# A change to a kernel

A Trainium2 kernel in Tile. Each change is traced through the code before it is run; then its result is given, and at the end why.

## The inputs

From the reference program:

~~~python
D_MODEL = 2048
BATCH = 1
SEQ = 256
DEPTH = 1
DEC_BATCH = 8
DEC_SEQ = 1
PAST_LEN = 2048
PAGE_SIZE = 128
A_CHUNK = 128
A_GROUP_DIM = 128
A_GROUPS = D_MODEL // A_GROUP_DIM
D_A = A_GROUPS * A_GROUP_DIM
B_HEADS = 16
B_HEAD_DIM = 128
D_B = B_HEADS * B_HEAD_DIM
CONV_W = 4
DELTA_CHUNK = 64
D_FF = 4 * D_MODEL
D_IN = 2 * D_A + 4 * D_B + 2 * B_HEADS + 2 * D_MODEL
ALPHA = (2.0 * DEPTH) ** 0.25
BETA_INIT = (8.0 * DEPTH) ** -0.25
LN_EPS = 1e-5
RMS_EPS = 1e-6
kernel_name = "hybrid_gmlp_gated_deltanet_deepnorm_step"
_first_inputs = setup_inputs
_narrow_inputs = setup_inputs
~~~

## The kernel

This version passes the check below. Parts that the changes do not touch are left out, as marked.

~~~python
from contextlib import ExitStack
import concourse.bass as bass
import concourse.tile as tile
from concourse import mybir
from concourse._compat import with_exitstack
F32 = mybir.dt.float32
F32R = mybir.dt.float32r
AF = mybir.ActivationFunctionType
ALU = mybir.AluOpType
PSUM = bass.MemoryType.PSUM
DRAM = bass.MemoryType.DRAM
P = 128
DM = 2048
KT = 16
TP = 256
TS = 8
T = TP + TS
H = 16
HG = 4
NG = 4
ALPHA = 2.0 ** 0.25
LN_EPS = 1e-5
# ... lines 23 to 29 stand in the diff
ONV = (5, 10, 14, 15)
# ... lines 31 to 41 stand in the diff
LEAD = 4
BIGB = 6
EB = 8
A_TABLE = 1300.0
# ... lines 46 to 51 stand in the diff
C_L1G = 224
C_L1B = 240
C_L2G = 256
C_L2B = 272
C_ON = 288
NCOL = 289
def stream_plan():
    plan = [("ba", 0)]
    def group(g):
        return [(s, 4 * g + j) for s in ("q", "k", "v") for j in range(HG)]
    for part in ORDER.split():
        kind, _, cut = part.partition(":")
        if kind[0] == "g" and kind[1].isdigit():
            plan += group(int(kind[1]))
        else:
            lo, hi = (int(c) for c in cut.split("-")) if cut else (0, 16)
# ... lines 68 to 73 left out
def hybrid_step(ctx: ExitStack, tc: tile.TileContext, I, O):
    nc = tc.nc
    V, S, G_, PE = nc.vector, nc.scalar, nc.gpsimd, nc.tensor
    plan = stream_plan()
    NB = len(plan)
    NH = 2 * NB
    const = ctx.enter_context(tc.tile_pool(name="const", bufs=1))
    bigp = ctx.enter_context(tc.tile_pool(name="big", bufs=BIGB))
    rawp = ctx.enter_context(tc.tile_pool(name="raw", bufs=RAW))
# ... lines 83 to 85 left out
    smp = ctx.enter_context(tc.tile_pool(name="sm", bufs=SMB))
    cvp = ctx.enter_context(tc.tile_pool(name="cv", bufs=CVB))
    psm = ctx.enter_context(tc.tile_pool(name="psm", bufs=PSM, space=PSUM))
# ... lines 89 to 95 left out
    dram = ctx.enter_context(tc.tile_pool(name="dram", bufs=1, space=DRAM))
# ... lines 97 to 102 left out
    def qt(name, shape, dt=F32):
        return pools["q"].tile(list(shape), dt, tag="q", name=nm(name))
    def dt_(name, shape):
        return pools["d"].tile(list(shape), F32, tag="d", name=nm(name))
    def spt(name, shape, dt=F32):
        return pools["s"].tile(list(shape), dt, tag=name, name=nm(name))
    def sm(name, shape, dt=F32):
        return smp.tile(list(shape), dt, tag="sm", name=nm(name))
    def et(name, shape=(P, T), dt=F32):
        return ep.tile(list(shape), dt, tag="e", name=nm(name))
    banks = [0]
    def axf(n=1):
        banks[0] -= n
    def ax(shape):
        banks[0] += 1
        return psa.tile(list(shape), F32, tag="ax", name=nm("ax"))
    def st_tile():
        return pss.tile([P, T], F32, tag="st", name=nm("st"))
    clk = {"p": 0.0, "v": 0.0, "a": 0.0, "y": 0.0, "g": 0.0, "d": 0.0}
    rdy = {}
    cur = [{"t": 0.0}]
# ... lines 124 to 127 left out
        return n
    def est(e, cost, out, ins, after=0.0):
        t = max(clk[e], after)
        for x in ins:
            if not isinstance(x, float):
                t = max(t, rdy.get(x.tensor.name, 0.0))
        clk[e] = t + cost
# ... lines 135 to 147 stand in the diff
    table = [None]
    TABLED = (AF.Silu, AF.Gelu, AF.Exp, AF.Sqrt, AF.Sigmoid)
    def act_cost(out, func, plain):
        c = 95 + 0.85 * free(out) + (0 if plain else 140)
        if func in TABLED and func != table[0]:
            table[0] = func
            c += A_TABLE
        return c
    def act(out, in_, func, scale=1.0, bias=None, after=0.0):
        plain = isinstance(scale, float) and bias is None
        est("a", act_cost(out, func, plain), out, [in_], after)
        if bias is None:
            S.activation(out=out, in_=in_, func=func, scale=scale)
        else:
            S.activation(out=out, in_=in_, func=func, scale=scale, bias=bias)
    def act_sum(out, in_, func, total):
        est("a", act_cost(out, func, True) + 60.0, out, [in_])
        rdy[total.tensor.name] = rdy[out.tensor.name]
        S.activation(out=out, in_=in_, func=func, accum_out=total)
    def scp(out, in_):
        est("a", act_cost(out, AF.Copy, True), out, [in_])
        S.copy(out=out, in_=in_)
    def vcp(out, in_):
        est("v", 70 + 0.52 * free(out), out, [in_])
        V.tensor_copy(out=out, in_=in_)
    def tt(out, a, b, op, after=0.0):
        est("v", 70 + 1.04 * free(out), out, [a, b], after)
        V.tensor_tensor(out=out, in0=a, in1=b, op=op)
    def ts(out, a, s1, s2, op0, op1=None):
        est("v", 70 + 1.04 * free(out), out, [a])
        if op1 is None:
            V.tensor_scalar(out=out, in0=a, scalar1=s1, scalar2=None, op0=op0)
        else:
            V.tensor_scalar(out=out, in0=a, scalar1=s1, scalar2=s2, op0=op0, op1=op1)
    def stt(out, a, s, b, op0, op1):
        est("v", 130 + 1.04 * free(out), out, [a, b])
        V.scalar_tensor_tensor(out=out, in0=a, scalar=s, in1=b, op0=op0, op1=op1)
    def recip(out, in_):
        est("v", 6.5 * free(out), out, [in_])
        V.reciprocal(out=out, in_=in_)
    def mm(out, lhsT, rhs, start, stop):
        n = free(rhs)
        est("p", max(n * (1.67 if rhs.dtype == F32 else 0.42), 214 if rhs.dtype == F32 else 107), out, [lhsT, rhs])
        PE.matmul(out=out, lhsT=lhsT, rhs=rhs, start=start, stop=stop)
    def tr(out, in_, idt):
        est("p", 109, out, [in_])
        PE.transpose(out, in_, idt)
    def bc_mid(ap, n):
        p, t = ap.shape
        return ap.unsqueeze(1).to_broadcast([p, n, t])
    def rsqrt(out, a, shape, scale=1.0):
        for _ in rsqrt_steps(out, a, shape, scale):
            pass
    def rsqrt_steps(out, a, shape, scale=1.0):
# ... lines 202 to 207 left out
        stt(t, a, -0.5, r, ALU.mult, ALU.mult)
        tt(t, t, r, ALU.mult)
        if isinstance(scale, float) and scale == 1.0:
            stt(out, t, 1.5, r, ALU.add, ALU.mult)
        else:
            ts(t, t, 1.5, scale, ALU.add, ALU.mult)
            tt(out, t, r, ALU.mult)
    cst = const.tile([P, P], F32, name="cst")
    ident = cst
    cols = const.tile([P, NCOL], F32, name="cols")
    ones = const.tile([P, P], F32, name="ones")
    selz = const.tile([P, 255], F32R, name="selz")
    sc8 = const.tile([8, 1], F32, name="sc8")
# ... lines 221 to 227 stand in the diff
    QKP = const.tile([P, 3, P], F32, name="QKP")
    ACC = const.tile([P, 2, P], F32, name="ACC")
    ebt = const.tile([P, 6], F32, name="ebt")
    VS = QKV[:, 2]
    MSV = const.tile([P, KT, TS], F32, name="MSV")
    w00 = const.tile([P, H], F32, name="w00")
    bs0 = const.tile([P, H], F32, name="bs0")
    wcv = cols[:, 0:192].rearrange("p (s h t) -> p s h t", s=3, h=16)
    def col(base, m):
        return cols[:, base + m:base + m + 1]
    d_gc = dram.tile([H, T], F32, name="d_gc")
    d_eg = dram.tile([H, T], F32, name="d_eg")
# ... lines 240 to 246 stand in the diff
    d_sga = dram.tile([KT, P, T], F32, name="d_sga")
    d_sg = dram.tile([KT, P, T], F32, name="d_sg")
    d_z = dram.tile([KT, P, T], F32, name="d_z")
    d_mac = dram.tile([KT, P, T], F32, name="d_mac")
    raw, whi, wlo = {}, {}, {}
    def dma_w(j):
# ... lines 253 to 255 left out
        raw[j] = rawp.tile([P, 8, P], F32, tag="raw", name="raw%d" % j)
        dma("y", out=raw[j], in_=I["wt"][b, :, 8 * h:8 * h + 8, :], after=lo_end.get(j - RAW, 0.0))
    def hi_w(j):
        if j >= NH:
            return
        whi[j] = whp.tile([P, 8, P], F32R, tag="hi", name="hi%d" % j)
# ... lines 262 to 265 left out
        wlo[j] = wlp.tile([P, 8, P], F32R, tag="lo", name="lo%d" % j)
        tt(wlo[j], raw.pop(j), whi[j].bitcast(F32), ALU.subtract, after=pe_end.get(j - LEAD, 0.0))
# ... lines 268 to 271 left out
    def mms(j):
# ... lines 273 to 276 left out
            ps_of[b] = psm.tile([P, T + 2], F32, tag="mm", name="mm%d" % b)
        ps = ps_of[b][:, 0:xh.shape[2]]
        hi, lo = whi.pop(j), wlo.pop(j)
        est("p", 24 * 113.0, ps, [hi, lo])
        pe_end[j] = clk["p"]
        for kk in range(8):
# ... lines 283 to 288 left out
    slot = [0]
# ... lines 290 to 308 left out
    def step(keep):
        for lane in lanes.values():
            n = 0
            while lane and n < 8 and free_now() and lane[0][2]["t"] <= clk["p"] - SLACK and has_banks(lane, keep):
                n += 1
                if advance(lane) == "wait":
                    break
    def require(name):
        while name not in done:
            own = [ln for ln in lanes.values() if any(c[0] == name for c in ln)]
            if own and has_banks(own[0], 0) and advance(own[0]) != "wait":
# ... lines 320 to 329 left out
    def queue(lane, name, gen):
        lanes[lane].append((name, gen, {"t": 0.0, "need": 0}))
    def wait_for(*names):
        while not all(n in done for n in names):
            yield "wait"
# ... lines 335 to 338 left out
    def ba_chain(ps):
# ... lines 340 to 342 left out
        sl = slice(32, 48)
# ... lines 344 to 371 left out
        V.memset(t[sl, 128:129], 0.0)
        V.memset(t[sl, 256:T], 0.0)
        yield
        V.tensor_tensor_scan(out=RW[sl, :], data0=t[sl, :], data1=rl[sl, :], initial=0.0, op0=ALU.mult, op1=ALU.add)
# ... lines 376 to 379 left out
        pc = ax([P, 2, 48])
        for c in range(2):
            tr(pc[:, c, :], RW[0:48, c * P:(c + 1) * P], ident[0:48, 0:48])
        for i, src in enumerate((z[sl, TP:T], RW[0:16, TP:T])):
            dma("g", out=d_es[i].rearrange("(h b) -> h b", b=TS), in_=src)
        yield
# ... lines 386 to 392 stand in the diff
        act(EGC, gc, AF.Exp)
# ... lines 394 to 400 stand in the diff
        axf()
        act(KDC, KDC, AF.Exp)
        yield
    def lnv_chain():
        va = ten["va"]
        acc = ten["vacc"]
        st = st_tile()
        mm(out=st, lhsT=ones, rhs=acc, start=True, stop=True)
        yield
        mu = qt("mu", (P, T))
        act(mu, st, AF.Copy, scale=1.0 / DM)
        ten.pop("vacc")
        yield
        s2 = qt("s2", (P, 2, T))
# ... lines 415 to 428 left out
        mm(out=st, lhsT=ones, rhs=s2[:, 0, :], start=True, stop=True)
# ... lines 430 to 443 left out
        for i in range(4):
# ... lines 445 to 455 left out
            for c in range(2):
                ps = ax([P, 4, P])
                for m in range(4):
                    tr(ps[:, m, :], va[:, 4 * i + m, c * P:(c + 1) * P], ident)
                pend.append((ps, c, i))
            yield
        flush()
        dma("g", out=O["v_s"], in_=vsa)
        tt(MSV, vsa, w00.unsqueeze(2).to_broadcast([P, H, TS]), ALU.mult)
        tt(MSV, MSV, bs0.unsqueeze(2).to_broadcast([P, H, TS]), ALU.add)
        ten.pop("va")
        yield
# ... lines 468 to 473 stand in the diff
        hs = slice(h0, h0 + HG)
        X = G[:, 12:16, :]
        tail = ten.pop("tail%d" % g)
        sc = qt("scs", (P, 3, HG, 3, TS))
        dma("y", out=sc, in_=I["sconv"][:, :, hs, :, :])
        dma("g", out=O["tails"][:, :, hs, :], in_=tail)
        yield
        sa = sm("sa", (P, 3, HG, TS))
        sb = sm("sb", (P, 3, HG, TS))
        def wv(t):
            return wcv[:, :, hs, t].unsqueeze(3).to_broadcast([P, 3, HG, TS])
        tt(sa, sc[:, :, :, 0, :], wv(0), ALU.mult)
        for t in (1, 2):
            tt(sb, sc[:, :, :, t, :], wv(t), ALU.mult)
            tt(sa, sa, sb, ALU.add)
# ... lines 489 to 495 stand in the diff
        for i in range(6):
            if i >= 2:
                hi, lo = hl.pop(i - 2)[1:]
                for e in range(2):
                    r_ = 2 * (i - 2) + e
                    z = selz[:, 127 - r_:255 - r_]
                    mm(out=st, lhsT=z, rhs=hi[:, e, :], start=(r_ == 0), stop=False)
                    mm(out=st, lhsT=z, rhs=lo[:, e, :], start=False, stop=(r_ == 7))
            if 1 <= i < 5:
                sq, hi, _ = hl[i - 1]
                lo = qt("sql", (P, 2, T), F32R)
                tt(lo, sq, hi.bitcast(F32), ALU.subtract)
                hl[i - 1] = (sq, hi, lo)
            if i < 4:
                vv = G[:, 2 * i:2 * i + 2, :]
                sq = X[:, 2 * (i % 2):2 * (i % 2) + 2, :]
                hi = qt("sqh", (P, 2, T), F32R)
# ... lines 513 to 517 left out
        ts(a, st[0:8, :], RMS_EPS, None, ALU.add)
        r = et("r", (8, T))
        yield from rsqrt_steps(r, a, (8, T), scale=sc8)
# ... lines 521 to 523 left out
        dma("y", out=X, in_=d_r[g, 4:8, :].partition_broadcast(P))
        yield
        yield
        tt(G[:, 4:8, :], G[:, 4:8, :], X, ALU.mult)
        yield
        dma("y", out=X, in_=d_r[g, 0:4, :].partition_broadcast(P))
        scp(out=QKV[:, 1, hs, :], in_=G[:, 4:8, TP:T])
        yield
# ... lines 532 to 566 stand in the diff
            yield
        for c in range(2):
# ... lines 569 to 575 stand in the diff
                dma("y", out=nd[c, a].rearrange("h j i -> j h i"), in_=Pm[c][s_, :, s_])
        for c in range(2):
            yield 2
# ... lines 579 to 600 stand in the diff
        axf()
        yield
        for h in range(HG):
            act(kd[:, 1, h, :], pk[1][:, h, :], AF.Copy, scale=KDC[:, 1, h0 + h:h0 + h + 1])
# ... lines 605 to 697 stand in the diff
            mm(out=ps1[:, h, :], lhsT=kd[:, 0, h, :], rhs=vn[:, h, :], start=True, stop=True)
        for h in range(HG):
# ... lines 700 to 706 stand in the diff
        for h in range(HG):
# ... lines 708 to 722 stand in the diff
            mm(out=po[:, h, :], lhsT=qd[:, h, :], rhs=s1[:, h, :], start=True, stop=False)
            mm(out=po[:, h, :], lhsT=Am[1][:, h, :], rhs=vn[:, h, :], start=False, stop=True)
# ... lines 725 to 731 stand in the diff
        dma("g", out=O["ssm_p"][hs].rearrange("h k v -> k h v"), in_=s1)
        yield
# ... lines 734 to 740 stand in the diff
        r = et("or", (P, 2, HG))
# ... lines 742 to 753 stand in the diff
            axf()
            dma("g", out=d_o[hs, :, c * P:(c + 1) * P].rearrange("h p t -> p h t"), in_=kd[:, c])
            yield
    def load_state(i, pool, bufs):
        t = pool.tile([P, SK, P], F32, tag="s", bufs=bufs, name=nm("Ss"))
        dma("y", out=t, in_=I["ssm"][:, SK * i:SK * i + SK, :], track=False)
        return t
# ... lines 761 to 766 stand in the diff
            tr(pt[:, i, :], QKV[:, i].rearrange("p h b -> p (h b)"), ident)
        yield
        act(QKP, pt, AF.Copy)
        axf()
        yield
        yield
        yield
        for k in range(P):
            i, kk = divmod(k, SK)
            for a in range(2):
                if k == 0:
                    ts(ACC[:, a], st[i][:, kk], QKP[:, a, k:k + 1], None, ALU.mult)
                else:
# ... lines 780 to 789 stand in the diff
        ts(ne, e, -1.0, None, ALU.mult)
        act_sum(tmp, tmp, AF.Copy, kq)
        ts(ACC[:, 0], ACC[:, 0], e, None, ALU.mult)
        stt(ACC[:, 1], ACC[:, 1], ne, QKP[:, 2], ALU.mult, ALU.add)
        yield
        tt(kq, kq, be, ALU.mult)
        stt(ACC[:, 0], ACC[:, 1], kq, ACC[:, 0], ALU.mult, ALU.add)
        ts(ACC[:, 1], ACC[:, 1], be, None, ALU.mult)
        yield
        act_sum(tmp, ACC[:, 0], AF.Square, ss)
        yield
        ts(ss, ss, 1.0 / P, RMS_EPS, ALU.mult, ALU.add)
        yield from rsqrt_steps(rr, ss, (P, 1))
        ts(ACC[:, 0], ACC[:, 0], rr, None, ALU.mult)
        yield 1
        po = ax([P, P])
        tr(po, ACC[:, 0], ident)
        yield
        act(VS.rearrange("p h b -> p (h b)"), po, AF.Copy)
        axf()
        yield
# ... lines 811 to 871 stand in the diff
    def ln_begin(r):
        st = st_tile()
        mm(out=st, lhsT=ones, rhs=r[:, 0, :], start=True, stop=True)
        c = ft("lc", (P, T))
        act(c, st, AF.Copy, scale=1.0 / P)
        ln["c"] = c
        ln["s1"] = ft("ls1", (P, T))
        ln["s2"] = ft("ls2", (P, T))
    def ln_sub(r, m):
        tt(r[:, m, :], r[:, m, :], ln["c"], ALU.subtract)
    def ln_sq(r, m):
        if m == 0:
            act(ln["s2"], r[:, 0, :], AF.Square)
# ... lines 885 to 897 left out
        mm(out=p1, lhsT=ones, rhs=s1, start=True, stop=True)
        p2 = ax([P, T])
        mm(out=p2, lhsT=ones, rhs=s2, start=True, stop=True)
        md = ft("md", (P, T))
        act(md, p1, AF.Copy, scale=1.0 / DM)
        t = ft("lt", (P, T))
        act(t, p1, AF.Square, scale=1.0 / DM)
# ... lines 905 to 909 left out
        rsqrt(rs, a, (P, T), scale=sign)
# ... lines 911 to 930 left out
    def evac_qkv(b, kind, m, ps):
        g, j = divmod(m, HG)
        s = "qkv".index(kind)
        jj = HG * s + j
        if jj == 0:
# ... lines 936 to 939 left out
            ten["G%d" % g] = big("G%d" % g)
            ten["tail%d" % g] = cvp.tile([P, 3, HG, 11], F32, tag="tail", name="tail%d" % g)
        G = ten["G%d" % g]
        tail = ten["tail%d" % g]
        cv = et("cv", (P, 3 + T))
        G_.memset(cv[:, 0:3], 0.0)
        cb = 4 * (16 * s + m)
        act(cv[:, 3:3 + T], ps, AF.Copy)
        ac = et("ac", (P, TP))
        act(ac, ps[:, 0:TP], AF.Copy, scale=col(cb, 3))
        yield
        for t in (2, 1, 0):
# ... lines 952 to 958 stand in the diff
    def evac_u(b, m, ps):
        gu = et("gu")
        act(gu, ps, AF.Gelu)
        pm = ax([P, 2, P])
        for c in range(2):
            mm(out=pm[:, c, :], lhsT=ten["vtok"][m // 4][:, c, m % 4, :], rhs=ten["ws"][m // 2][0][:, m % 2, :], start=True, stop=True)
        bsv = ten["ws"].pop(m // 2)[1][:, 1, :] if m % 2 else ten["ws"][m // 2][1][:, 0, :]
        yield
        mx = et("mx", (P, 2, P))
        tt(mx, pm, bc_mid(bsv, 2), ALU.add)
        axf()
        tt(gu[:, 0:TP], mx.rearrange("p c t -> p (c t)"), gu[:, 0:TP], ALU.mult)
        tt(gu[:, TP:T], MSV[:, m, :], gu[:, TP:T], ALU.mult)
        dma("g", out=d_ya[m], in_=gu)
# ... lines 973 to 978 left out
        G_.affine_select(out=w, in_=w, pattern=[[0, 2], [1, P]], base=0, channel_multiplier=-1,
                         compare_op=ALU.is_ge, fill=0.0)
# ... lines 981 to 1009 left out
    def evac_pb(b, m, ps):
# ... lines 1011 to 1015 left out
        hi, lo = rhs["wo"]
# ... lines 1017 to 1091 left out
    def evac_up(b, n, ps):
# ... lines 1093 to 1095 left out
        hi, lo = rhs["dn%d" % (n // 16)]
# ... lines 1097 to 1136 left out
    def ln_tail(r):
        s1, s2 = ln["s1"], ln["s2"]
        p1 = st_tile()
        mm(out=p1, lhsT=ones, rhs=s1, start=True, stop=False)
        mm(out=p1, lhsT=ones, rhs=r[:, 15, :], start=False, stop=True)
        sq = ln_sq(r, 15)
        p2 = psm.tile([P, T + 2], F32, tag="mm", name="mmln")[:, 0:T]
        mm(out=p2, lhsT=ones, rhs=s2, start=True, stop=False)
        mm(out=p2, lhsT=ones, rhs=sq, start=False, stop=True)
        md = ft("md", (P, T))
        act(md, p1, AF.Copy, scale=-1.0 / DM)
        t = ft("lt", (P, T))
        act(t, p1, AF.Square, scale=1.0 / DM)
# ... lines 1150 to 1157 left out
        def sub(eng):
            lo, hi = subs.pop(0) if eng is V else subs.pop()
            eng.tensor_tensor(out=r[:, lo:hi, :], in0=r[:, lo:hi, :], in1=bc_mid(md, hi - lo), op=ALU.add)
        for _ in range(NPOOL):
# ... lines 1162 to 1188 left out
        ps = ps_of.pop(b)
# ... lines 1190 to 1213 left out
    with tc.manual_schedule():
# ... lines 1215 to 1218 left out
        raw[0] = rawp.tile([P, 8, P], F32, tag="raw", name="raw0")
        for part in START:
            if part[0] == "w":
                sl = slice(*part[1:])
                dma("y", out=raw[0][:, sl, :], in_=I["wt"][0, :, sl, :])
            elif part[0] == "x":
                sl = slice(*part[1:])
                dma("y", out=xs[:, sl, :], in_=I["xt"][:, sl, :])
            else:
                dma_w(part[1])
        dma("y", out=cst, in_=I["cst"])
        dma("y", out=rows2, in_=I["rows2"])
        dma("y", out=cols, in_=I["cols"])
        dma("g", out=w00, in_=I["w00"].partition_broadcast(P))
        dma("g", out=bs0, in_=I["bs0"].partition_broadcast(P))
# ... lines 1234 to 1239 stand in the diff
        wlo[0] = wlp.tile([P, 8, P], F32R, tag="lo", name="lo0")
        for part in START:
            if part[0] == "w":
                sl = slice(*part[1:])
                split2(whi[0][:, sl, :], wlo[0][:, sl, :], raw[0][:, sl, :])
                if part[2] == 8:
                    raw.pop(0)
# ... lines 1247 to 1256 left out
        for j in range(NH):
# ... lines 1258 to 1260 left out
            if j == 40:
                dma("g", out=O["conv_keep"], in_=I["conv_keep"])
            if h == 0 and b + 2 < NB and plan[b + 2] == ("u", 0):
                load_ws(0)
            if h == 0:
# ... lines 1266 to 1268 left out
                    if m % 2 == 1 and m < 15:
                        load_ws((m + 1) // 2)
                elif kind in ("pa", "pb"):
                    if m == 0:
                        require("ya" if kind == "pa" else "yb")
                    load_mc(kind, m)
# ... lines 1275 to 1280 stand in the diff
            run_evacs()
            if h == 1:
# ... lines 1283 to 1289 stand in the diff
    "y": (P, KT, T),
    "tails": (P, 3, H, 11),
    "ssm_p": (H, P, P),
    "v_s": (P, KT, TS),
    "conv_keep": (TS, 2, 3 * DM),
    "ssm_s": (P, P, P),
}
def arrange(inputs):
    import numpy as np
    f = {k: np.asarray(v) for k, v in inputs.items()}
    f32 = np.float32
    w_in = f["w_in"][0]
    plan = stream_plan()
    wt = np.zeros((len(plan), P, KT, P), f32)
# ... lines 1304 to 1306 left out
    for b, (kind, m) in enumerate(plan):
# ... lines 1308 to 1313 left out
        elif kind in ("pa", "pb", "wo", "up", "up0"):
            w = f[{"pa": "w_proj_a", "pb": "w_proj_b", "wo": "w_o", "up": "w_up", "up0": "w_up"}[kind]][0]
# ... lines 1316 to 1319 left out
    x = np.concatenate([f["x_prompt"][0], f["x_sample"][:, 0]], axis=0)
    xt = np.ascontiguousarray(x.T.reshape(KT, P, T).transpose(1, 0, 2))
    def cvec(v):
        return v[0].reshape(-1, P).T
    cols = np.concatenate(
        [f["w_conv"][0].reshape(4, 48, P).transpose(2, 1, 0).reshape(P, 192)]
        + [cvec(f[n]) for n in ("ln_v_g", "ln_v_b", "ln1_g", "ln1_b", "ln2_g", "ln2_b", "w_onorm")], axis=1)
    rows2 = np.zeros((48, 2), f32)
# ... lines 1328 to 1334 stand in the diff
        "xt": xt,
        "cols": np.ascontiguousarray(cols),
        "rows2": rows2,
        "cst": cst,
        "eye": eye,
        "sconv": np.ascontiguousarray(sc.reshape(TS, 3, 3, H, P).transpose(4, 2, 3, 1, 0)),
        "conv_keep": np.ascontiguousarray(sc[:, 1:]),
        "ssm": np.ascontiguousarray(f["state_ssm"][0].transpose(1, 0, 2, 3)).reshape(P, P, P),
        "wst": np.ascontiguousarray(f["w_s"][0].transpose(2, 0, 1)),
        "b_s": np.ascontiguousarray(f["b_s"][0]),
        "w00": np.ascontiguousarray(f["w_s"][0][:, 0, 0]),
        "bs0": np.ascontiguousarray(f["b_s"][0][:, 0]),
# ... lines 1347 to 1362 left out
def kernel(**inputs):
# ... lines 1364 to 1367 left out
    ins = {n: nc.dram_tensor("in_" + n, a.shape, mybir.dt.from_np(a.dtype), kind="ExternalInput").ap()
# ... lines 1369 to 1374 left out
~~~

## The check

Each version is built for the chip and then run in the instruction-level simulator with its race detector on. The run must end, and the outputs must be finite and agree with the reference within bounds. A version can fail by a data race, a semaphore race, a deadlock, NaN or inf, wrong values, a read of memory that it has not written, or a refusal by the build. The simulator fills memory that was never written with NaN and refuses most reads of bytes that still belong to an earlier tile. Tile gives a tile its slot at its first write; tiles of one tag take their slots in the order in which the code first writes them, while other ready work may be reordered; a deadlock over slots is found when the kernel is built.

## Change 1, to the kernel above

~~~diff
--- before.py
+++ after.py
@@ -23,7 +23,7 @@
 RMS_EPS = 1e-6
 FF_Q = 4
 ORDER = "g0 g1 va g2 ga g3 gb u z pa pb wo"
-FS_STEP = 1700.0
+FS_STEP = 1300.0
 NUP = 15
 NPE = 5
 NPOOL = 3
@@ -31,11 +31,11 @@
 START = (("w", 0, 4), ("x", 0, 4), ("w", 4, 8), ("x", 4, 8), ("x", 8, 12), ("b", 1), ("x", 12, 16), ("b", 2), ("b", 3))
 LANES = "fdnms"
 QB = 5
-DB = 8
+DB = 6
 PSM = 2
 PSA = 5
-SB = 2
-SK = 8
+SB = 4
+SK = 4
 SMB = 4
 CVB = 2
 RAW = 4
@@ -46,6 +46,7 @@
 V_AHEAD = 3600.0
 A_AHEAD = 3000.0
 SLACK = 300.0
+DMA_LAG = 1700.0
 C_CONV = 0
 C_LVG = 192
 C_LVB = 208
@@ -135,13 +136,13 @@
         f = clk[e] + 60.0
         rdy[out.tensor.name] = f
         cur[0]["t"] = max(cur[0]["t"], f)
-    def dma(q, out, in_, track=True, after=0.0):
-        t = max(clk[q], after, rdy.get(in_.tensor.name, 0.0))
+    def dma(q, out, in_, track=True, after=0.0, ready=None, key=None):
+        t = max(clk[q], after, rdy.get(in_.tensor.name, 0.0) if ready is None else ready)
         clk[q] = t + (1050.0 if q == "g" else 60.0)
         n = max(out.shape[0] * free(out), in_.shape[0] * free(in_))
         clk["d"] = max(clk["d"], t + 1300.0) + 4.0 * n / 360.0
-        f = clk["d"] + 700.0
-        rdy[out.tensor.name] = f
+        f = clk["d"] + (700.0 if out.tensor.name.startswith("raw") else DMA_LAG)
+        rdy[key or out.tensor.name] = f
         if track and not out.tensor.name.startswith("out_"):
             cur[0]["t"] = max(cur[0]["t"], f)
         (G_ if q == "g" else nc.sync).dma_start(out=out, in_=in_)
@@ -221,7 +222,9 @@
     rows2 = const.tile([48, 2], F32, name="rows2")
     COL = const.tile([P, 2, 48], F32, name="COL")
     EGC = const.tile([P, 2, H], F32, name="EGC")
-    NBE = const.tile([P, 2, H], F32, name="NBE")
+    NEG = const.tile([P, 2, H], F32, name="NEG")
+    NP = const.tile([P, 6, P], F32, name="NP")
+    TI = const.tile([P, 4, P], F32, name="TI")
     KDC = const.tile([P, 2, H], F32, name="KDC")
     EGL = const.tile([P, 2, H], F32, name="EGL")
     QKV = const.tile([P, 3, H, TS], F32, name="QKV")
@@ -240,7 +243,8 @@
     d_bt = dram.tile([H, T], F32, name="d_bt")
     d_r = dram.tile([NG, 8, T], F32, name="d_r")
     d_n = dram.tile([NG, 2, 4, HG, 32, 32], F32, name="d_n")
-    d_t = dram.tile([NG, 2, 4, HG, 32, 32], F32, name="d_t")
+    d_t = dram.tile([NG, 2, 4, HG, 8, 4, 32], F32, name="d_t")
+    d_p = dram.tile([NG, 2, P, HG, P], F32, name="d_p")
     d_es = dram.tile([2, H * TS], F32, name="d_es")
     d_o = dram.tile([H, P, TP], F32, name="d_o")
     d_ya = dram.tile([KT, P, T], F32, name="d_ya")
@@ -386,7 +390,6 @@
         for i in range(2):
             dma("g", out=ebt[:, i:i + 1], in_=d_es[i].unsqueeze(1))
         yield
-        vcp(out=COL[:, :, 0:16], in_=pc[:, :, 0:16])
         vcp(out=COL[:, :, 32:48], in_=pc[:, :, 32:48])
         axf()
         gc = COL[:, :, 32:48]
@@ -394,7 +397,7 @@
         yield 1
         pg = ax([P, 2, H])
         mm(out=pg, lhsT=ident[:, 127:128].to_broadcast([P, P]), rhs=gc, start=True, stop=True)
-        stt(NBE, EGC, -1.0, COL[:, :, 0:16], ALU.mult, ALU.mult)
+        ts(NEG, EGC, -1.0, None, ALU.mult)
         yield
         tt(KDC, pg, gc, ALU.subtract)
         act(EGL, pg, AF.Exp)
@@ -468,6 +471,9 @@
     def flat(G, b0, shape):
         v = G[:, b0:b0 + 4, :].rearrange("p a t -> p (a t)")[:, 0:1024]
         return v.rearrange("p (c h d) -> p c h d", c=2, h=HG)
+    def vsam(G):
+        v = G[:, 8:12, :].rearrange("p a t -> p (a t)")[:, 1024:1056]
+        return v.rearrange("p (h b) -> p h b", h=HG)
     def norm_chain(g):
         G = ten["G%d" % g]
         h0 = HG * g
@@ -489,7 +495,8 @@
         tt(sb, tail[:, :, :, 3:11], wv(3), ALU.mult)
         tt(sa, sa, sb, ALU.add)
         yield
-        act(G[:, 0:12, TP:T], sa.rearrange("p s h b -> p (s h) b"), AF.Silu)
+        act(G[:, 0:8, TP:T], sa[:, 0:2].rearrange("p s h b -> p (s h) b"), AF.Silu)
+        act(vsam(G), sa[:, 2], AF.Silu)
         yield
         st = st_tile()
         hl = {}
@@ -532,35 +539,32 @@
         yield
         tt(G[:, 0:4, :], G[:, 0:4, :], X, ALU.mult)
         yield
-        bts = X[:, :, 0:TP]
-        dma("y", out=bts, in_=d_bt[hs, 0:TP].partition_broadcast(P))
         scp(out=QKV[:, 0, hs, :], in_=G[:, 0:4, TP:T])
-        scp(out=QKV[:, 2, hs, :], in_=G[:, 8:12, TP:T])
-        yield
-        yield
-        tt(bts, G[:, 4:8, 0:TP], bts, ALU.mult)
+        scp(out=QKV[:, 2, hs, :], in_=vsam(G))
         yield
     def delta_chain(g):
         yield from wait_for("ba", "n%d" % g)
         G = ten["G%d" % g]
         h0 = HG * g
         hs = slice(h0, h0 + HG)
-        X = G[:, 12:16, :]
-        vb, kd, Zv = flat(G, 8, 4), flat(G, 12, 4), flat(G, 0, 4)
+        R, kd = flat(G, 8, 4), flat(G, 12, 4)
         qd = G[:, 4:8, 0:P]
         nd, tdd = d_n[g], d_t[g]
         yield 2
         D = [dt_("D", (P, HG, P)) for _ in range(2)]
         for c in range(2):
             dma("y", out=D[c], in_=d_gc[hs, c * P:(c + 1) * P].partition_broadcast(P))
-        pv = [ax([P, HG, P]) for _ in range(2)]
+        bN = sm("bN", (P, 32))
+        for kq in range(4):
+            dma("y", out=bN[32 * kq:32 * kq + 32, :],
+                in_=d_bt[hs, 0:TP].rearrange("h (x i) -> x h i", i=32))
+        pv = [ax([P, 4, P]) for _ in range(2)]
         for c in range(2):
-            for h in range(HG):
-                tr(pv[c][:, h, :], G[:, 8 + h, c * P:(c + 1) * P], ident)
+            for a in range(4):
+                tr(pv[c][:, a, :], R[:, c, a, :], ident)
         yield
         for c in range(2):
-            for h in range(HG):
-                act(vb[:, c, h, :], pv[c][:, h, :], AF.Copy, scale=COL[:, c, h0 + h:h0 + h + 1])
+            act(R[:, c], pv[c], AF.Copy)
             axf()
             for h in range(HG):
                 ts(D[c][:, h, :], D[c][:, h, :], COL[:, c, 32 + h0 + h:33 + h0 + h], 0.0, ALU.subtract, ALU.min)
@@ -569,7 +573,7 @@
             act(D[c], D[c], AF.Exp)
             G_.affine_select(out=D[c], in_=D[c], pattern=[[0, HG], [1, P]], base=0, channel_multiplier=-1,
                              compare_op=ALU.is_ge, fill=0.0)
-        Pm, Am = [], []
+        Pm = []
         def diag_out(c):
             for a in range(4):
                 s_ = slice(32 * a, 32 * a + 32)
@@ -579,22 +583,23 @@
             pp, pa = ax([P, HG, P]), ax([P, HG, P])
             for h in range(HG):
                 kc = G[:, 4 + h, c * P:(c + 1) * P]
-                mm(out=pp[:, h, :], lhsT=kc, rhs=X[:, h, c * P:(c + 1) * P], start=True, stop=True)
+                mm(out=pp[:, h, :], lhsT=kc, rhs=kc, start=True, stop=True)
                 mm(out=pa[:, h, :], lhsT=kc, rhs=G[:, h, c * P:(c + 1) * P], start=True, stop=True)
             yield
-            pm, am = dt_("P", (P, HG, P)), dt_("A", (P, HG, P))
+            pm = dt_("P", (P, HG, P))
             tt(pm, pp, D[c], ALU.mult)
-            tt(am, pa, D[c], ALU.mult)
+            tt(D[c], pa, D[c], ALU.mult)
             axf(2)
             Pm.append(pm)
-            Am.append(am)
         yield 2
         pk = [ax([P, HG, P]) for _ in range(2)]
         for c in range(2):
             for h in range(HG):
                 tr(pk[c][:, h, :], G[:, 4 + h, c * P:(c + 1) * P], ident)
-        diag_out(0)
-        diag_out(1)
+        for c in range(2):
+            diag_out(c)
+            dma("y", out=d_p[g, c], in_=Pm[c])
+        Pm = None
         yield
         for h in range(HG):
             act(kd[:, 0, h, :], pk[0][:, h, :], AF.Copy, scale=KDC[:, 0, h0 + h:h0 + h + 1])
@@ -605,93 +610,93 @@
         axf()
         dma("y", out=qd, in_=d_eg[hs, P:2 * P].partition_broadcast(P))
         yield
-        Ni = dt_("Ni", (32, 16, 32))
-        Nj = dt_("Nj", (32, 16, 32))
+        N = [dt_("N", (P, 16, 32)) for _ in range(2)]
         ndf = nd.rearrange("c a h j i -> (c a h) j i")
-        dma("y", out=Ni, in_=ndf[:, 0:16, :])
-        dma("y", out=Nj, in_=ndf[:, 16:32, :])
+        for s in range(2):
+            for kq in range(4):
+                dma("y", out=N[s][32 * kq:32 * kq + 32], in_=ndf[:, 16 * s:16 * s + 16, :])
         yield
         tt(qd, G[:, 0:4, P:2 * P], qd, ALU.mult)
         yield
-        Ti = G[0:32, 0:4, :].rearrange("p a t -> p (a t)")[:, 0:1024].rearrange("p (i k) -> p i k", i=32)
-        dma("y", out=Ti, in_=I["eye"])
-        for c in range(2):
-            for a in range(4):
-                s_ = slice(32 * a, 32 * a + 32)
-                G_.memset(Pm[c][s_, :, s_], 0.0)
-        yield
+        Tt = G[:, 0, 0:256].rearrange("p (k i) -> p k i", i=32)
+        dma("y", out=Tt, in_=I["eye"])
+        yield
+        yield
+        tt(Tt, Tt, bc_mid(bN, 8), ALU.mult)
+        for s in range(2):
+            tt(N[s], N[s], bc_mid(bN, 16), ALU.mult)
         yield
         cost = 0.0
         tmp = None
         for j in range(31):
-            n, m = 31 - j, j + 1
+            n, m = 31 - j, j // 4 + 1
             if tmp is None:
-                tmp = et("tmp", (32, 256))
-            tv = tmp[:, 0:n * m].rearrange("p (n m) -> p n m", n=n)
-            src = (Ni if j < 16 else Nj)[:, j % 16, j + 1:32]
-            tt(tv, src.unsqueeze(2).to_broadcast([32, n, m]), bc_mid(Ti[:, j, 0:m], n), ALU.mult)
-            tt(Ti[:, j + 1:32, 0:m], Ti[:, j + 1:32, 0:m], tv, ALU.subtract)
-            cost += 2 * (70 + 1.05 * n * m)
+                tmp = et("tmp", (P, 256))
+            tv = tmp[:, 0:n * m].rearrange("p (m n) -> p m n", n=n)
+            src = N[j // 16][:, j % 16, j + 1:32]
+            tt(tv, bc_mid(src, m), Tt[:, 0:m, j].unsqueeze(2).to_broadcast([P, m, n]), ALU.mult)
+            tt(Tt[:, 0:m, j + 1:32], Tt[:, 0:m, j + 1:32], tv, ALU.subtract)
+            cost += 2 * (130 + 1.05 * n * m)
             if cost > FS_STEP and j < 30:
                 cost, tmp = 0.0, None
                 yield
         yield
-        dma("y", out=tdd.rearrange("c a h i k -> (c a h) i k"), in_=Ti)
-        Ni = Nj = tmp = None
-        TD = []
-        for c in range(2):
-            td = dt_("TD", (P, HG, P))
-            G_.memset(td, 0.0)
-            TD.append(td)
-        yield
-        for c in range(2):
-            for a in range(4):
-                s_ = slice(32 * a, 32 * a + 32)
-                dma("y", out=TD[c][s_, :, s_], in_=tdd[c, a].rearrange("h i k -> i h k"))
-        yield
-        yield
-        yield
-        UD = []
-        for c in range(2):
+        for kq in range(4):
+            dma("y", out=tdd.rearrange("c a h k q i -> (c a h) k q i")[:, :, kq, :], in_=Tt[32 * kq:32 * kq + 32])
+        N = tmp = bN = None
+        yield
+        yield
+        if g:
+            yield from wait_for("f%d" % (g - 1))
+        load_blocks(g, 0)
+        yield
+        yield
+        queue("f", "f%d" % g, final_chain(g, D))
+    def pair(b, a):
+        return (0, 3, 5)[b] + a - b - 1
+    def load_blocks(g, c):
+        for h in range(HG):
+            sh = slice(32 * h, 32 * h + 32)
+            dma("y", out=TI[sh, :, sh], in_=d_t[g][c, :, h].rearrange("a k q i -> (k q) a i"))
+        for b in range(3):
+            for h in range(HG):
+                sh = slice(32 * h, 32 * h + 32)
+                o = pair(b, b + 1)
+                dma("y", out=NP[sh, o:o + 3 - b, sh],
+                    in_=d_p[g, c, 32 * b:32 * b + 32, h, 32 * b + 32:P].rearrange("j (a i) -> j a i", i=32))
+    def solve(Rc, vn):
+        for a in range(4):
+            if a:
+                yield 1
+                ps = ax([P, P])
+                for b in range(a):
+                    mm(out=ps, lhsT=NP[:, pair(b, a), :], rhs=Rc[:, b, :], start=(b == 0), stop=(b == a - 1))
+                yield
+                tt(Rc[:, a, :], Rc[:, a, :], ps, ALU.subtract)
+                axf()
             yield 1
-            pz = ax([P, HG, P])
+            pt = ax([P, P])
+            mm(out=pt, lhsT=TI[:, a, :], rhs=Rc[:, a, :], start=True, stop=True)
+            yield
+            act(Rc[:, a, :], pt, AF.Copy)
+            axf()
+            yield
+            at = rdy[Rc.tensor.name]
             for h in range(HG):
-                mm(out=pz[:, h, :], lhsT=Pm[c][:, h, :], rhs=TD[c][:, h, :], start=True, stop=True)
-            ud = dt_("UD", (P, HG * P))
-            est("v", 600.0, ud, [TD[c]])
-            V.transpose(out=ud, in_=TD[c].rearrange("p h i -> p (h i)"))
-            UD.append(ud.rearrange("p (h i) -> p h i", h=HG))
-            yield
-            act(Zv[:, c], pz, AF.Copy)
-            axf()
-        U = [dt_("U", (P, HG, P)) for _ in range(2)]
-        for it in range(3):
-            yield 2
-            pu = [ax([P, HG, P]) for _ in range(2)]
-            for c in range(2):
-                for h in range(HG):
-                    mm(out=pu[c][:, h, :], lhsT=Zv[:, c, h, :], rhs=(UD if it == 0 else U)[c][:, h, :],
-                       start=True, stop=True)
-            yield
-            for c in range(2):
-                tt(U[c], UD[c], pu[c], ALU.subtract)
-            axf(2)
-        queue("f", "f%d" % g, final_chain(g, U, Am))
-    def final_chain(g, U, Am):
+                dma("y", out=vn[32 * a:32 * a + 32, h], in_=Rc[32 * h:32 * h + 32, a, :], ready=at, key="vn",
+                    track=(a == 3))
+    def final_chain(g, Am):
         G = ten.pop("G%d" % g)
         h0 = HG * g
         hs = slice(h0, h0 + HG)
-        vb, kd = flat(G, 8, 4), flat(G, 12, 4)
+        R, kd = flat(G, 8, 4), flat(G, 12, 4)
         sv = flat(G, 0, 4)
         s1, vn = sv[:, 0], sv[:, 1]
         qd = G[:, 4:8, 0:P]
-        yield 1
-        pv = ax([P, HG, P])
-        for h in range(HG):
-            mm(out=pv[:, h, :], lhsT=U[0][:, h, :], rhs=vb[:, 0, h, :], start=True, stop=True)
-        yield
-        act(vn, pv, AF.Copy)
-        axf()
+        ks = G[:, 4:8, P:2 * P]
+        yield from solve(R[:, 0], vn)
+        load_blocks(g, 1)
+        yield
         yield 2
         ps1, po = ax([P, HG, P]), ax([P, HG, P])
         for h in range(HG):
@@ -700,7 +705,7 @@
             mm(out=po[:, h, :], lhsT=Am[0][:, h, :], rhs=vn[:, h, :], start=True, stop=True)
         yield
         act(s1, ps1, AF.Copy)
-        act(vb[:, 0], po, AF.Copy)
+        act(R[:, 0], po, AF.Copy)
         axf(2)
         yield 1
         pks = ax([P, HG, P])
@@ -708,15 +713,18 @@
             mm(out=pks[:, h, :], lhsT=G[:, 4 + h, P:2 * P], rhs=s1[:, h, :], start=True, stop=True)
         yield
         for h in range(HG):
-            stt(vb[:, 1, h, :], pks[:, h, :], NBE[:, 1, h0 + h:h0 + h + 1], vb[:, 1, h, :], ALU.mult, ALU.add)
+            act(ks[:, h, :], pks[:, h, :], AF.Copy, scale=NEG[:, 1, h0 + h:h0 + h + 1])
         axf()
-        yield 1
-        pv = ax([P, HG, P])
-        for h in range(HG):
-            mm(out=pv[:, h, :], lhsT=U[1][:, h, :], rhs=vb[:, 1, h, :], start=True, stop=True)
-        yield
-        act(vn, pv, AF.Copy)
-        axf()
+        yield
+        at = rdy[G.tensor.name]
+        for a in range(4):
+            for h in range(HG):
+                dma("y", out=vn[32 * h:32 * h + 32, a], in_=ks[32 * a:32 * a + 32, h], ready=at)
+        yield
+        yield
+        tt(R[:, 1], R[:, 1], vn, ALU.add)
+        yield from solve(R[:, 1], vn)
+        yield
         yield 2
         po, ps2 = ax([P, HG, P]), ax([P, HG, P])
         for h in range(HG):
@@ -725,7 +733,7 @@
         for h in range(HG):
             mm(out=ps2[:, h, :], lhsT=kd[:, 1, h, :], rhs=vn[:, h, :], start=True, stop=True)
         yield
-        act(vb[:, 1], po, AF.Copy)
+        act(R[:, 1], po, AF.Copy)
         for h in range(HG):
             stt(s1[:, h, :], s1[:, h, :], EGL[:, 1, h0 + h:h0 + h + 1], ps2[:, h, :], ALU.mult, ALU.add)
         axf(2)
@@ -734,7 +742,7 @@
         ss = et("ss", (P, 2, HG))
         for c in range(2):
             for h in range(HG):
-                act_sum(kd[:, c, h, :], vb[:, c, h, :], AF.Square, ss[:, c, h:h + 1])
+                act_sum(kd[:, c, h, :], R[:, c, h, :], AF.Square, ss[:, c, h:h + 1])
             yield
         a = et("oa", (P, 2, HG))
         ts(a, ss, 1.0 / P, RMS_EPS, ALU.mult, ALU.add)
@@ -742,12 +750,12 @@
         yield from rsqrt_steps(r, a, (P, 2, HG))
         yield
         for c in range(2):
-            tt(vb[:, c], vb[:, c], r[:, c].unsqueeze(2).to_broadcast([P, HG, P]), ALU.mult)
+            tt(R[:, c], R[:, c], r[:, c].unsqueeze(2).to_broadcast([P, HG, P]), ALU.mult)
         yield 2
         pt = [ax([P, HG, P]) for _ in range(2)]
         for c in range(2):
             for h in range(HG):
-                tr(pt[c][:, h, :], vb[:, c, h, :], ident)
+                tr(pt[c][:, h, :], R[:, c, h, :], ident)
         yield
         for c in range(2):
             act(kd[:, c], pt[c], AF.Copy)
@@ -761,6 +769,7 @@
     def sample_chain():
         yield from wait_for("ba", "n0", "n1", "n2", "n3")
         st = {i: load_state(i, pools["s"], SB) for i in range(SB)}
+        NT = P // SK
         yield 1
         pt = ax([P, 3, P])
         for i in range(3):
@@ -780,10 +789,10 @@
                     stt(ACC[:, a], st[i][:, kk], QKP[:, a, k:k + 1], ACC[:, a], ALU.mult, ALU.add)
             if kk == SK - 1:
                 st.pop(i)
-            if kk == 3 and i >= 1 and i - 1 + SB < P // SK:
+            if kk == 1 and i >= 1 and i - 1 + SB < NT:
                 st[i - 1 + SB] = load_state(i - 1 + SB, pools["s"], SB)
             if kk % 2:
-                yield
+                yield "wait"
         e, be, ne, kq, ss, rr = (ebt[:, i:i + 1] for i in range(6))
         tmp = et("tmp", (P, P))
         tt(tmp, QKP[:, 0], QKP[:, 1], ALU.mult)
@@ -811,61 +820,56 @@
     def ya_chain():
         yield from wait_for("f2")
         hi, lo = big("yah", dt=F32R), big("yal", dt=F32R)
-        cur = None
-        for i in range(9):
-            nxt = None
+        t = {}
+        for i in range(10):
             if i < 8:
-                nxt = qt("yld", (P, 2, T))
-                dma("y", out=nxt, in_=d_ya[2 * i:2 * i + 2].rearrange("m p t -> p m t"))
-            if cur is not None:
-                sl = slice(2 * i - 2, 2 * i)
-                act(hi[:, sl, :], cur, AF.Copy)
-                yield
-                tt(lo[:, sl, :], cur, hi[:, sl, :].bitcast(F32), ALU.subtract)
-            cur = nxt
+                t[i] = qt("yld", (P, 2, T))
+                dma("y", out=t[i], in_=d_ya[2 * i:2 * i + 2].rearrange("m p t -> p m t"))
+            if i >= 2:
+                sl = slice(2 * i - 4, 2 * i - 2)
+                tt(lo[:, sl, :], t.pop(i - 2), hi[:, sl, :].bitcast(F32), ALU.subtract)
+            if 1 <= i < 9:
+                act(hi[:, 2 * i - 2:2 * i, :], t[i - 1], AF.Copy)
             yield
         rhs["pa"] = (hi, lo)
     def yb_chain():
-        yield from wait_for("f3", "samp")
+        yield from wait_for("f3", "samp", "ya")
         hi, lo = big("ybh", dt=F32R), big("ybl", dt=F32R)
-        cur = None
-        for i in range(9):
-            nxt = None
+        t = {}
+        for i in range(10):
+            if i >= 2:
+                sl = slice(2 * i - 4, 2 * i - 2)
+                tt(lo[:, sl, :], t.pop(i - 2)[1], hi[:, sl, :].bitcast(F32), ALU.subtract)
             if i < 8:
-                nxt = (qt("yo", (P, 2, TP)), qt("yz", (P, 2, T)))
-                dma("y", out=nxt[0], in_=d_o[2 * i:2 * i + 2].rearrange("m p t -> p m t"))
-                dma("y", out=nxt[1], in_=d_z[2 * i:2 * i + 2].rearrange("m p t -> p m t"))
-            if cur is not None:
+                t[i] = (qt("yo", (P, 2, TP)), qt("yz", (P, 2, T)))
+                dma("y", out=t[i][0], in_=d_o[2 * i:2 * i + 2].rearrange("m p t -> p m t"))
+                dma("y", out=t[i][1], in_=d_z[2 * i:2 * i + 2].rearrange("m p t -> p m t"))
+            if 1 <= i < 9:
                 sl = slice(2 * i - 2, 2 * i)
-                o, z = cur
+                o, z = t[i - 1]
                 stt(z[:, :, 0:TP], o, col(C_ON, 0), z[:, :, 0:TP], ALU.mult, ALU.mult)
                 stt(z[:, :, TP:T], VS[:, sl, :], col(C_ON, 0), z[:, :, TP:T], ALU.mult, ALU.mult)
-                yield
                 act(hi[:, sl, :], z, AF.Copy)
-                yield
-                tt(lo[:, sl, :], z, hi[:, sl, :].bitcast(F32), ALU.subtract)
-            cur = nxt
+                t[i - 1] = (None, z)
             yield
         rhs["pb"] = (hi, lo)
     def state_chain():
         n = P // SK
         st = {i: load_state(i, pools["f"], 3) for i in range(2)}
-        yield
-        yield
+        for _ in range(3):
+            yield "wait"
         for i in range(n):
             s = st.pop(i)
             act(s, s, AF.Copy, scale=ebt[:, 0:1])
-            yield
+            yield "wait"
             for k in range(SK):
                 kk = SK * i + k
                 stt(s[:, k], ACC[:, 1], QKP[:, 1, kk:kk + 1], s[:, k], ALU.mult, ALU.add)
-                if k % 2:
-                    yield
+            yield "wait"
             dma("y", out=O["ssm_s"][:, SK * i:SK * i + SK, :], in_=s)
-            yield
             if i + 2 < n:
                 st[i + 2] = load_state(i + 2, pools["f"], 3)
-            yield
+            yield "wait"
     def ft(name, shape):
         return pools["f"].tile(list(shape), F32, tag="l", bufs=7, name=nm(name))
     ln = {}
@@ -952,7 +956,11 @@
             stt(ac, cv[:, t:t + TP], col(cb, t), ac, ALU.mult, ALU.add)
         G_.tensor_copy(out=tail[:, s, j, :], in_=cv[:, 3 + TP - 3:3 + T])
         yield
-        act(G[:, jj, 0:TP], ac, AF.Silu)
+        if s == 2:
+            vp = G[:, 8:12, :].rearrange("p a t -> p (a t)")[:, 0:1024].rearrange("p (x h i) -> p x h i", h=HG, i=32)
+            act(vp[:, :, j, :], ac.rearrange("p (x i) -> p x i", i=32), AF.Silu)
+        else:
+            act(G[:, jj, 0:TP], ac, AF.Silu)
         if jj == 11:
             queue("n", "n%d" % g, norm_chain(g))
             queue("d", "d%d" % g, delta_chain(g))
@@ -1234,6 +1242,8 @@
         G_.memset(ones, 1.0)
         G_.memset(selz.bitcast(F32), 0.0)
         G_.memset(selz.bitcast(F32)[:, 127:128], 1.0)
+        G_.memset(NP, 0.0)
+        G_.memset(TI, 0.0)
         G_.memset(sc8, 1.0)
         G_.memset(sc8[0:4, :], float(P) ** -0.5)
         whi[0] = whp.tile([P, 8, P], F32R, tag="hi", name="hi0")
@@ -1275,6 +1285,7 @@
                 elif kind == "up" and m == NUP:
                     require("x1")
             mms(j)
+            step(1 if any(k == "u" for k, _ in plan[b:b + 4]) else 0)
             hi_w(j + LEAD)
             lo_w(j + LEAD - 1)
             dma_w(j + LEAD - 1 + RAW)
@@ -1283,7 +1294,6 @@
                 gen = evac(b)
                 if next(gen, done) is not done:
                     evacs.append(gen)
-            step(1 if any(k == "u" for k, _ in plan[b:b + 4]) else 0)
         while evacs:
             run_evacs()
 _OUT_SHAPES = {
@@ -1328,7 +1338,8 @@
     rows2[32:48, 0] = f["a_log"][0]
     rows2[32:48, 1] = f["dt_bias"][0]
     cst = np.eye(P, dtype=f32)
-    eye = np.ascontiguousarray(np.broadcast_to(np.eye(32, dtype=f32).reshape(1, 32, 32), (32, 32, 32)))
+    eye = np.eye(32, dtype=f32).reshape(8, 4, 32).transpose(1, 0, 2)
+    eye = np.ascontiguousarray(np.broadcast_to(eye[:, None], (4, 32, 8, 32))).reshape(P, 8, 32)
     sc = f["state_conv"][0]
     return {
         "wt": wt,
~~~

### Trace

1. Inventory, in diff order.
- Constants: `FS_STEP` drops to 1300, `DB` goes 8 to 6, `SB`/`SK` go 2/8 to 4/4, and `DMA_LAG` is new. `dma` gains `ready` and `key`, which alter only the cost clocks.
- Const tiles: `NBE` becomes `NEG`; `NP` [P,6,P] and `TI` [P,4,P] are added.
- DRAM: `d_t` is reshaped to [..,8,4,32]; `d_p` is added.
- `ba_chain`: the beta columns are no longer copied; `NEG` = -EGC.
- `norm_chain`: sample v goes to `vsam(G)`, and the beta product into X is dropped.
- `delta_chain`: v arrives packed, `bN` (tag sm) is new, A lives in `D[c]`, N spans 128 partitions, and `Tt` is transposed.
- New `load_blocks` and `solve`; `final_chain` uses them.
- Sample, ya, yb and state chains have new yields and rotation.
- `evac_qkv` writes v packed. `NP` and `TI` are zeroed. `step` moves before `hi_w`. `eye` is rebuilt.

2. Packed v. `vp` views flat elements 0:1024 of G[:,8:12,:] as (x h i), with x=8, h=4, i=32. Head j writes `vp[:, :, j, :]`, [P,8,32], from `ac` [P,(8 32)]. `R[:, c, a, :]` is elements 512c+128a up to +128, that is x=4c+a with all (h,i). All four heads fill it. After `tr(pv[c][:, a, :], ...)` and `act(R[:, c], pv[c], AF.Copy)`, partition is (h,i) and free is d. `vsam` takes 1024:1056 of 1056 elements, disjoint from it. It is written by the Silu and read by `scp(out=QKV[:, 2, hs, :], in_=vsam(G))`.

3. Does anything printed still need the removed beta data? `vb` scaling, the X product and `NBE` all go. Beta now enters through `bN`, read from `d_bt`. `delta_chain` starts after `wait_for("ba", ...)`, and the earlier version read `d_bt` in the same range, so the source is written.

4. `bN` load: destination `bN[32*kq:32*kq+32, :]` is [32,32]; the source `"h (x i) -> x h i"` is [8,4,32]. Both have 1024 elements, in the order x,h,i. Partition 4x+h is c*16+a*4+h, matching `(c a h)`. Only the shapes differ. The other printed DMAs use equal shapes. The Trainium skill does not say whether the builder demands equal shapes, only that the DGE takes SBUF partitions from dim 0, which holds here. This stays an open risk of a refusal.

5. Forward substitution. `eye` places row 4k+q at partition group q, slot k, and `Tt[p,k,i]` starts as delta(4k+q,i) times beta_i. `nd` is [j,i], scaled by beta_i over both N tiles. Trip j=0: n=31, m=1, 31 elements. Trip j=16: n=15, m=5, 75 elements, from `N[1][:,0,17:32]`. Trip j=30: n=1, m=8. Every product is below 256, so `tmp` holds it. For row k, T[j,k] is zero when k>j, and m=j//4+1 slots cover all k<=j. The result is (I+BN)^-1 B, transposed.

6. `Tt` occupies G[:,0,0:256]. Its old contents are q columns. `tt(qd, G[:, 0:4, P:2 * P], qd, ALU.mult)` reads them first, and the A matmuls read columns 0:P earlier. No live q data is lost.

7. Blocks. `d_t` is written by four DMAs, kq=0..3, each [32,8,32], covering every q. `TI[sh, :, sh]` is [32,4,32] from "(k q) a i", so partition k holds T[i,k], which is the lhsT form. `pair` gives 0,1,2 / 3,4 / 5, filling six slots. The NP source rows are 32b..32b+31 with columns 32b+32 onward; j<i there, so the select kept them. Off-diagonal head squares are zero from `G_.memset(NP, 0.0)` and `G_.memset(TI, 0.0)`, and later loads write only the diagonal squares. No unwritten read arises.

8. `solve`. At a=0: TI matmul, then copy. At a=2: pairs (0,2)=1 and (1,2)=3 accumulate with start at b=0 and stop at b=1. At a=3: slots 2, 4, 5. Each accumulation has its own `ax` tile, so no second start clears its bits. The subtraction has one PSUM input, which VectorE permits. Algebra: u_a = T_a(v_a - sum P u_b), with T_a carrying beta. This agrees with the earlier system.

9. Redistribution. `vn[32a+i,h]` comes from `Rc[32h+i,a]`, token-major. In chunk 1 the residual -eg*k*s1 is token-major in `ks`, and `vn[32 * h:32 * h + 32, a]` from `ks[32 * a:32 * a + 32, h]` inverts the mapping. `ks` overlays the k chunk only after all four `pks` matmuls; `kd` was made before. `vn` is flat 512:1024, away from `s1` at 0:512. DMA completion is not implied by queue order, but these are Tile tiles and Tile adds the waits. `ready` and `key` do not touch dependencies.

10. Can two groups collide in `NP`/`TI`? `load_blocks(g, 0)` follows `wait_for("f%d" % (g - 1))`, so group g-1's matmuls are already traced; Tile adds the write-after-read wait. `load_blocks(g, 1)` follows solve 0.

11. `DB`=6. Peak: D of g (2), D of g+1 (2), Pm of g+1 (2), which is 6. N of g+1 is first written after `diag_out` and the `d_p` DMA, Pm's last readers, so those slots free without needing later work. When g+2 begins, f(g) is done. No cycle appears. `bN` is 128 B per partition in a tag that already holds 384 B tiles. One bN plus sa and sb fit in 4 slots.

12. Sample rotation. i=1, kk=1 loads tile 4 after tile 0's last read; i=28 loads 31; at i=29 the index 32 fails `< NT`. State: two tiles ahead, 3 bufs, last load 31. ya keeps 3 q tiles. yb pops z(i-2) before allocating, so its peak is 4 of `QB`=5. yb now waits on "ya". The lane assignment is left out, but pa is required before pb.

13. `yield "wait"` makes a lane advance once per `step`. State needs about 3+32*3=99 advances, and nothing printed after the main loop drains lanes. The up stage gives at least two halves for each of many blocks; exact counts are left out. How `require` treats a "wait" from the sample lane is also in lines left out. Moving `step` ahead of `evac` reorders tracing without swapping a producer and its reader in the printed lines.

14. Space. Const grows by 3072+2048 B, the d tag falls by 4096 B, the s tag stays at 8 KiB, and f's s tag falls by 6 KiB. Net growth is about 1 KiB where d is open. The total cannot be formed.

15. Weighing. No certain fault found. The open points are the unequal shapes in the `bN` DMA (refusal) and lane draining (unwritten output or stall). The riskiest new access is the matmul over full `NP`/`TI` tiles, closed by the two memsets and the f(g-1) wait. The forecast is a pass.

Verdict before the run: it passes the check (chance of passing: 69 in 100).

### Result

The version passed the check. It also gave the right result on a Trainium2 chip.

## Why change 1 passed

A near version deadlocked:

~~~text
DeadlockException: Deadlock detected!
Tile raw96_3734 (needed by I-3735, InstDMACopy from kernel.py::147) is waiting for a slot of tag 'raw' of pool 'raw' (bufs=4); all of that tag's slots are held by raw92_3541, raw93_3593, raw94_3637, raw95_3691.
Tile A_149_3699 (needed by I-3701, InstTensorTensor from kernel.py::175) is waiting for a slot of tag 'd' of pool 'dq' (bufs=8); all of that tag's slots are held by A_140_3602, A_91_2308, A_97_2391, D_122_3335, P_139_3601, P_148_3698, P_96_2390, bN_123_3338.
Tile mm46_3847 (needed by I-3848, InstMatmult from kernel.py::286) is waiting for a slot of tag 'mm' of pool 'psm' (bufs=2); all of that tag's slots are held by mm44_3662, mm45_3766.
[cut]
~~~

From that version to this one (the hunks that bear on the fault; 9 others are left out):

~~~diff
--- before.py
+++ after.py
@@ -32,8 +32,8 @@
 LANES = "fdnms"
 QB = 5
-DB = 8
+DB = 6
 PSM = 2
 PSA = 5
-SB = 2
+SB = 4
 SK = 4
 SMB = 4
@@ -244,4 +245,5 @@
     d_n = dram.tile([NG, 2, 4, HG, 32, 32], F32, name="d_n")
     d_t = dram.tile([NG, 2, 4, HG, 8, 4, 32], F32, name="d_t")
+    d_p = dram.tile([NG, 2, P, HG, P], F32, name="d_p")
     d_es = dram.tile([2, H * TS], F32, name="d_es")
     d_o = dram.tile([H, P, TP], F32, name="d_o")
@@ -553,5 +555,5 @@
         for c in range(2):
             dma("y", out=D[c], in_=d_gc[hs, c * P:(c + 1) * P].partition_broadcast(P))
-        bN = dt_("bN", (P, 32))
+        bN = sm("bN", (P, 32))
         for kq in range(4):
             dma("y", out=bN[32 * kq:32 * kq + 32, :],
@@ -572,5 +574,5 @@
             G_.affine_select(out=D[c], in_=D[c], pattern=[[0, HG], [1, P]], base=0, channel_multiplier=-1,
                              compare_op=ALU.is_ge, fill=0.0)
-        Pm, Am = [], []
+        Pm = []
         def diag_out(c):
             for a in range(4):
@@ -585,18 +587,18 @@
                 mm(out=pa[:, h, :], lhsT=kc, rhs=G[:, h, c * P:(c + 1) * P], start=True, stop=True)
             yield
-            pm, am = dt_("P", (P, HG, P)), dt_("A", (P, HG, P))
+            pm = dt_("P", (P, HG, P))
             tt(pm, pp, D[c], ALU.mult)
-            tt(am, pa, D[c], ALU.mult)
+            tt(D[c], pa, D[c], ALU.mult)
             axf(2)
             Pm.append(pm)
-            Am.append(am)
         yield 2
-        D = None
         pk = [ax([P, HG, P]) for _ in range(2)]
         for c in range(2):
             for h in range(HG):
                 tr(pk[c][:, h, :], G[:, 4 + h, c * P:(c + 1) * P], ident)
-        diag_out(0)
-        diag_out(1)
+        for c in range(2):
+            diag_out(c)
+            dma("y", out=d_p[g, c], in_=Pm[c])
+        Pm = None
         yield
         for h in range(HG):
@@ -647,11 +649,11 @@
         if g:
             yield from wait_for("f%d" % (g - 1))
-        load_blocks(g, 0, Pm)
-        yield
-        yield
-        queue("f", "f%d" % g, final_chain(g, Pm, Am))
+        load_blocks(g, 0)
+        yield
+        yield
+        queue("f", "f%d" % g, final_chain(g, D))
     def pair(b, a):
         return (0, 3, 5)[b] + a - b - 1
-    def load_blocks(g, c, Pm):
+    def load_blocks(g, c):
         for h in range(HG):
             sh = slice(32 * h, 32 * h + 32)
@@ -662,5 +664,5 @@
                 o = pair(b, b + 1)
                 dma("y", out=NP[sh, o:o + 3 - b, sh],
-                    in_=Pm[c][32 * b:32 * b + 32, h, 32 * b + 32:P].rearrange("j (a i) -> j a i", i=32))
+                    in_=d_p[g, c, 32 * b:32 * b + 32, h, 32 * b + 32:P].rearrange("j (a i) -> j a i", i=32))
     def solve(Rc, vn):
         for a in range(4):
@@ -679,6 +681,10 @@
             act(Rc[:, a, :], pt, AF.Copy)
             axf()
-            dma("y", out=vn[32 * a:32 * a + 32], in_=Rc[:, a, :].rearrange("(h i) v -> i h v", h=HG))
-    def final_chain(g, Pm, Am):
+            yield
+            at = rdy[Rc.tensor.name]
+            for h in range(HG):
+                dma("y", out=vn[32 * a:32 * a + 32, h], in_=Rc[32 * h:32 * h + 32, a, :], ready=at, key="vn",
+                    track=(a == 3))
+    def final_chain(g, Am):
         G = ten.pop("G%d" % g)
         h0 = HG * g
@@ -690,5 +696,5 @@
         ks = G[:, 4:8, P:2 * P]
         yield from solve(R[:, 0], vn)
-        load_blocks(g, 1, Pm)
+        load_blocks(g, 1)
         yield
         yield 2
~~~

The place most easily broken is tag `d`, now cut to `DB = 6`. The deciding rule comes from the message: a first write waits while all of its tag's slots are held.

In the near version, the older group still held `A_91`, `A_97` and `P_96` for its final chain. `load_blocks(g, 1, Pm)` had yet to read that P tile. The newer group held `D_122`, `bN_123`, `P_139`, `A_140` and `P_148`, which makes 8 of 8. `A_149` needed a ninth. `D_122` is likely the second D tile. Its last reader was `tt(am, pa, D[c], ALU.mult)`, the write that was waiting. The older tiles' readers likely stood behind that blocked work. The `raw96` and `mm46` waits are likely knock-on.

Now `tt(D[c], pa, D[c], ALU.mult)` puts A in D's slot, and `bN = sm("bN", (P, 32))` leaves the tag. `dma("y", out=d_p[g, c], in_=Pm[c])` with `Pm = None` ends P before the wait on the previous final chain. The peak is the older group's two D plus the newer group's two D and two P: exactly 6. The two N tiles then take P's slots. Their DMAs follow P's last readers in trace order, so no later work is needed.

The trace in hindsight. The forecast was right. Step 11 decided it: "D of g (2), D of g+1 (2), Pm of g+1 (2), which is 6" recounts to 6. It also saw that N waits only on earlier readers of Pm. It did not name the in-place write to `D[c]` as what keeps the count at 6, though step 1 listed it.

Recounts hold: 75 elements at trip 16, slots 2, 4, 5 at a=3, a yb peak of 4, and 99 advances.

The pass settles step 4's doubt that the unequal `bN` shapes might be refused, and step 13's about draining lanes in this schedule. Steps 12 and 13 rested partly on left-out lane code; step 14's total stayed unformed.

To carry over. When a change cuts a tag's `bufs` or lets chains of two groups overlap, list every tile of that tag live across both groups at each first write. Check that the slot being waited for is freed by work already traced, not by the waiting write itself or work behind it.
